# A change to a kernel

A Trainium2 kernel in raw Bass. Each change is traced through the code before it is run; then its result is given, and at the end why.

## The inputs

From the reference program:

~~~python
D_MODEL = 1024
BATCH = 1
SEQ = 256
DEPTH = 2
CTX_LEN = 256
GRID_W = 64
HEAD_DIM = 64
NA_WIDTH = D_MODEL // 2
NA_HEADS = NA_WIDTH // HEAD_DIM
NA_WIN_ROWS = 8
NA_WIN_COLS = 16
NA_QCB = 16
NA_KCB = 32
RW_WIDTH = D_MODEL // 4
RW_HEADS = RW_WIDTH // HEAD_DIM
RW_DECAY_RANK = 64
RW_A_RANK = 64
RW_GATE_RANK = 128
RW_LORA = RW_DECAY_RANK + RW_A_RANK + RW_GATE_RANK
RW_IN = 3 * RW_WIDTH + 2 * RW_LORA
RW_GN_EPS = 64e-5
CV_WIDTH = D_MODEL // 4
CV_CONV_LEN = 31
MIX_WIDTH = NA_WIDTH + RW_WIDTH + CV_WIDTH
IN_WIDTH = 3 * NA_WIDTH + RW_IN + 2 * CV_WIDTH
D_FF = 2816
N_EXPERTS = 8
TOP_K = 2
D_FF_EXPERT = 3584
MOE_BLOCK = 128
N_DENSE_LAYERS = (DEPTH + 1) // 2
N_MOE_LAYERS = DEPTH // 2
RMS_EPS = 1e-6
LN_EPS = 1e-5
D_MIX = D_MODEL
N_Q_HEADS = 8
N_KV_HEADS = 2
GQA_GROUP = N_Q_HEADS // N_KV_HEADS
ATTN_W = N_Q_HEADS * HEAD_DIM
KV_W = N_KV_HEADS * HEAD_DIM
N_SG_HEADS = 4
SG_W = N_SG_HEADS * HEAD_DIM
SG_CHUNK = 128
N_CONV_GROUPS = 4
CONV_K = 3
Q_BLOCK = 128
def setup_inputs(seed=0):
    out = dict(first_inputs(seed))
    for name, value in second_inputs(seed + 1).items():
        if name != "x":
            out[name + "_2"] = value
    return out
def setup_inputs(seed=0):
    import zlib
    import numpy as np
    out = dict(_drawn_inputs(seed))
    spreads = {}
    factors = {'norm1_g': 4.32,
     'na_rpb': 8.0,
     'rw_w2': 3.552,
     'rw_k_k': 3.847,
     'rw_k_a': 3.358,
     'rw_gn_g': 5.64,
     'rw_gn_b': 5.291,
     'cv_dw_b': 4.106,
     'cv_ln_g': 8.0,
     'cv_ln_b': 6.199,
     'norm1_g_2': 3.796,
     'q_norm_g_2': 86.993,
     'k_norm_g_2': 83.574,
     'sg_norm_g_2': 45.24,
     'norm2_g_2': 19.362,
     'norm2_g': 3.282,
     'sg_b_2': 4.489}
    for name, (base, spread) in spreads.items():
        noise = np.random.default_rng([zlib.crc32(name.encode()), seed]).standard_normal(out[name].shape)
        drawn = base * np.exp(spread * noise) if base else spread * noise
        out[name] = jnp.asarray(drawn.astype(out[name].dtype))
    for name, factor in factors.items():
        out[name] = (out[name] * factor).astype(out[name].dtype)
    return out
~~~

## The kernel

This version passes the check below. Parts that the changes do not touch are left out, as marked.

~~~python
from contextlib import ExitStack
import numpy as np
import concourse.bass as bass
from concourse import mybir
F32 = mybir.dt.float32
F32R = mybir.dt.float32r
ACT = mybir.ActivationFunctionType
ALU = mybir.AluOpType
AX = mybir.AxisListType
P = 128
D = 1024
KT = D // P
CTX, LAT = 256, 256
T = CTX + LAT
DH = 64
# ... lines 16 to 18 left out
CV_TAPS, CV_PAD = 31, 15
D_FF, D_FFE, N_EXP = 2816, 3584, 8
# ... lines 21 to 27 left out
FF_UNITS, FFE_UNITS = D_FF // UNIT, D_FFE // UNIT
MOD_PARTS = 6 * D // UNIT
SG_CHUNK = 128
ARENA, GLU_AT, ROOT_AT = 22680, 21536, 22048
# ... lines 32 to 34 left out
for _name, _n in [("norm1_g", 8), ("norm2_g", 8), ("mod_b", 48), ("mu_prev", 10), ("mu_next", 10),
                  ("w0", 4), ("a0", 4), ("k_k", 2), ("k_a", 2), ("r_k", 2), ("gn_g", 2), ("gn_b", 2),
                  ("cv_b", 2), ("cv_g", 2), ("cv_beta", 2), ("cv_w", 2 * CV_TAPS), ("final_g", 8)]:
# ... lines 38 to 58 left out
def constants():
# ... lines 60 to 65 left out
    put("head_sum", (p[:, None] // DH == p[None, :] // DH) * 1.0)
# ... lines 67 to 80 left out
    f = p % DH
    axis, half, freq = f // 32, (f % 32) // 16, f % 16
# ... lines 83 to 87 left out
    put("sin", (np.sin(ang) * np.where(half == 0, -1.0, 1.0)[:, None]).astype(np.float32))
    partner = np.where(half == 0, p + 16, p - 16)
# ... lines 90 to 97 left out
    for at, v in ((EPS_RMS, 1e-6), (EPS_LN, 1e-5), (EPS_GN, 64e-5), (EPS_KK, 1e-12)):
# ... lines 99 to 114 left out
    def at(self, name):
        return self.s.at(self.names.index(name) + 1)
# ... lines 117 to 122 left out
    def at(self, k):
        return max(self.n + k, 0) if isinstance(k, int) else k + self.n
def build(nc, parts, xt_in, ct_in, con_in, par1_in, par2_in, lora_in, gate2_in, router_in, bias_in,
# ... lines 126 to 129 left out
    def S(name):
        if name not in sems:
            sems[name] = Signal(ctx.enter_context(nc.semaphore(name)))
        return sems[name]
# ... lines 134 to 163 left out
        def __init__(self, at=0, buf=None, size=ARENA):
# ... lines 165 to 264 left out
        def __init__(self, cols, at, buf=None):
# ... lines 266 to 277 left out
        def sum(self, pe, k, before=0):
# ... lines 279 to 282 left out
    class Normed:
# ... lines 284 to 297 left out
        def scale(self, dve, k, dst):
# ... lines 299 to 331 left out
        def on_dve(self, dve):
            if not self.inverted:
                self.invert(dve)
            for k in range(KT + 1):
                if k < KT:
                    self.scale(dve, k, hT)
# ... lines 338 to 344 left out
    class Modulation:
        def __init__(self, runs):
# ... lines 347 to 349 left out
            self.copied, self.turned, self.next = S("mod_row_copied"), S("mod_turned"), 0
# ... lines 351 to 359 left out
        def half(self, pe):
            m, quarter = divmod(self.next, 4)
            self.next += 1
# ... lines 363 to 403 left out
    def modulation(runs, ready, x_loaded, late, normed, next_high):
        mod, stat = Modulation(runs), normed.stat
        ahead = Ahead(next_high, 0, 0, count=1)
        @block.sync
        def _(sp):
            load_parts(sp, mod.n)
        @block.tensor
        def _(pe):
# ... lines 412 to 414 left out
            for _ in range(2 * mod.n):
                mod.half(pe)
            mod.last(pe)
        @block.scalar
        def _(act):
# ... lines 420 to 426 left out
            for m in range(mod.n // 2):
                mod.copy(act, m)
# ... lines 429 to 431 left out
        def _(dve):
# ... lines 433 to 444 left out
            mod.store(dve)
# ... lines 446 to 452 left out
    def project(tiles, tokens, which, high, after=None):
# ... lines 454 to 485 left out
        def _(pe):
            freed = {"act": 0, "dve": 0}
            def terms(t, k, wh, wl):
                tile = tiles[t]
                if "tok" in tile:
                    c = slice(tile["tok"] * P, (tile["tok"] + 1) * P)
                    o = bank(t % 8)[:, 0:UNIT]
                    pairs = [(x[:, k, c], w[:, k, :]) for x, w in ((x_high, wh), (x_high, wl), (x_low, wh))]
                else:
                    lo, hi = tile["cols"]
                    c = slice(tile["j"] * P, (tile["j"] + 1) * P)
                    o = bank(t % 8)[:, 0:hi - lo]
                    pairs = [(w[:, k, c], x[:, k, lo:hi]) for w, x in ((wh, x_high), (wh, x_low), (wl, x_high))]
                for n, (left, right) in enumerate(pairs):
                    mm = pe.matmul(o, left, right, start=k == 0 and n == 0, stop=k == KT - 1 and n == 2)
                if k == KT - 1:
                    done = used if closes[t] else ready
                    mm.then_inc(done.h, done.one())
            opening = [t for t in range(len(tiles)) if tiles[t]["part"] == 0]
            wh, wl = (v3(w, KT) for w in take_split_part(pe, high, first, 0))
            for k in range(KT):
                if not isinstance(tokens, Halved):
                    pe.wait_ge(t_low.h, t_low.at(k + 1))
                for t in opening:
                    terms(t, k, wh, wl)
            part = 0
            for t in range(len(opening), len(tiles)):
                if tiles[t]["part"] != part:
                    part = tiles[t]["part"]
                    wh, wl = (v3(w, KT) for w in take_split_part(pe, high, first + part, part))
                if t >= 8:
                    o = tiles[t - 8]["owner"]
                    freed[o] += 1
                    pe.wait_ge(free[o].h, free[o].at(freed[o]))
                for k in range(KT):
                    terms(t, k, wh, wl)
                if after:
                    after(pe, t)
        stream["got"] += n_parts
        def tile_done(t):
            if closes[t]:
                return used.h, first + tiles[t]["part"] + 1
            return ready.h, ready.at(sum(not c for c in closes[:t + 1]))
        return tile_done, free, next_high, next_low
    class Taps:
        def __init__(self, l, glu, lo_seq):
            self.l, self.glu, self.lo_seq, self.next = l, glu, lo_seq, 0
            self.acc = [mixT[:, 6 + i, lo_seq * CTX:T].rearrange("p (s t) -> p s t", t=CTX) for i in range(2)]
        def some(self, dve, count):
            tap, acc = S("cv_tap"), self.acc
            for t in range(self.next, min(self.next + count, CV_TAPS)):
                for i in range(2):
                    src = self.glu[:, i, self.lo_seq:2, t:t + CTX]
                    if t >= 1:
                        dve.wait_ge(tap.h, tap.at(2 * (t - 1) + i + 1))
                    wt = Q1(self.l, "cv_w", 2 * t + i)
                    if t == 0:
                        dve.tensor_scalar(acc[i], src, wt, Q1(self.l, "cv_b", i), ALU.mult, ALU.add).then_inc(tap.h, tap.one())
# ... lines 544 to 550 stand in the diff
        ptr = [v3(a.take(nk_max // P * LAT), nk_max // P) for _ in range(2)]
        st = a.take(2 * 6, 2)
        top = lambda i: st[:, i % 2, 0:2]
        below = lambda i: st[:, i % 2, 2:4]
        total = lambda i: st[:, i % 2, 4:6]
        s_ok, mm_ok, m_ok, e_ok, ri_ok, n_ok, t_ok, c_ok, o_ok, w_ok = (S(f"attn_{x}") for x in (
            "scores", "rowmax", "max", "exp", "inverse", "probs", "probs_turned", "turned_copied", "out", "out_copied"))
        b_ok = S("attn_biased")
        N = len(pairs)
        halves = [slice(0, DH), slice(DH, 2 * DH)]
        score_bank = lambda i, h: bank(2 * (i % 2) + h)
        width = lambda i: len(pairs[i][3]) * P
        @block.sync
        def _(sp):
            load_parts(sp, mod.n)
        @block.tensor
        def _(pe):
            def scores(i):
                tile, qc, kcols = pairs[i][0:3]
                if i >= 2:
                    pe.wait_ge(e_ok.h, e_ok.at(2 * (i - 1)))
                at = 0
                for lo, hi in kcols:
                    for h, hs in enumerate(halves):
                        mm = pe.matmul(score_bank(i, h)[:, at:at + hi - lo], q[hs, tile, qc:qc + P], k[hs, k_tile(tile), lo:hi],
                                       start=True, stop=True)
                    at += hi - lo
                mm.then_inc(s_ok.h, s_ok.one())
            def turn(i):
                for h in range(2):
                    pe.wait_ge(n_ok.h, n_ok.at(2 * i + h + 1))
                    if i:
                        pe.wait_ge(c_ok.h, c_ok.at(2 * (i - 1) + h + 1))
                    for t in range(len(pairs[i][3])):
                        mm = pe.transpose(bank(4 + h)[:, t * P:(t + 1) * P], pr[:, i % 2, h, t * P:(t + 1) * P], C("ident"))
                    mm.then_inc(t_ok.h, t_ok.one())
            def values(g):
                tile, _, _, vt, _, _ = pairs[2 * g]
# ... lines 589 to 591 left out
                for t, tv in enumerate(vt):
                    for h, hs in enumerate(halves):
                        vc = v_col(tile, h)
                        mm = pe.matmul(bank(6)[hs, 0:LAT], v[:, tv, vc:vc + DH], ptr[h][:, t, :],
                                       start=t == 0, stop=t == len(vt) - 1)
                mm.then_inc(o_ok.h, o_ok.one())
            for i in range(N + 3):
                if i < N:
                    scores(i)
                if 1 <= i <= N:
                    mod.half(pe)
                if i >= 3 and (i - 3) % 2:
                    values((i - 3) // 2)
                if 2 <= i <= N + 1:
                    turn(i - 2)
        @block.vector
        def _(dve):
            def tops(i):
                dve.wait_ge(s_ok.h, s_ok.at(i + 1))
                if i >= 2:
                    dve.wait_ge(e_ok.h, e_ok.at(2 * (i - 1)))
                    dve.wait_ge(n_ok.h, n_ok.at(2 * (i - 1)))
                bias = pairs[i][4]
                if bias is not None:
                    for h in range(2):
                        near = score_bank(i, h)[:, 0:LAT]
                        dve.tensor_tensor(near, near, bias[h], ALU.add).then_inc(b_ok.h, b_ok.one())
                    dve.wait_ge(b_ok.h, b_ok.at(2 * (i + 1)))
                for h in range(2):
                    dve.tensor_reduce(top(i)[:, h:h + 1], score_bank(i, h)[:, 0:width(i)], AX.X, ALU.max)\
                        .then_inc(mm_ok.h, mm_ok.one())
                dve.wait_ge(mm_ok.h, mm_ok.at(2 * (i + 1)))
                dve.tensor_scalar(below(i), top(i), -scale, None, ALU.mult).then_inc(m_ok.h, m_ok.one())
            def normalise(i):
                dve.wait_ge(e_ok.h, e_ok.at(2 * (i + 1)))
                dve.reciprocal(top(i), total(i)).then_inc(ri_ok.h, ri_ok.one())
                dve.wait_ge(ri_ok.h, ri_ok.at(i + 1))
                for h in range(2):
                    p_ = pr[:, i % 2, h, 0:width(i)]
                    dve.tensor_scalar(p_, p_, top(i)[:, h:h + 1], None, ALU.mult).then_inc(n_ok.h, n_ok.one())
            def copy_out(g):
                tile, _, _, _, _, oc = pairs[2 * g]
                dve.wait_ge(o_ok.h, o_ok.at(g + 1))
                dve.tensor_copy(mixT[:, tile, oc:oc + LAT], bank(6)[:, 0:LAT]).then_inc(w_ok.h, w_ok.one())
            for i in range(N + 5):
                if i < N:
# ... lines 638 to 643 stand in the diff
        def _(act):
            def exp(i):
                act.wait_ge(m_ok.h, m_ok.at(i + 1))
                if i >= 2:
                    act.wait_ge(t_ok.h, t_ok.at(2 * (i - 1)))
                    act.wait_ge(n_ok.h, n_ok.at(2 * (i - 1)))
                for h in range(2):
                    act.activation(pr[:, i % 2, h, 0:width(i)], score_bank(i, h)[:, 0:width(i)], ACT.Exp,
                                   bias=below(i)[:, h:h + 1], scale=scale, accum_out=total(i)[:, h:h + 1])\
                        .then_inc(e_ok.h, e_ok.one())
            def copy_turned(i):
                g, j, nt = i // 2, i % 2, len(pairs[i][3])
                if g >= 1 and not j:
                    act.wait_ge(o_ok.h, o_ok.at(g))
                for h in range(2):
                    act.wait_ge(t_ok.h, t_ok.at(2 * i + h + 1))
                    act.activation(ptr[h][:, 0:nt, j * P:(j + 1) * P], v3(bank(4 + h)[:, 0:nt * P], nt), ACT.Copy)\
                        .then_inc(c_ok.h, c_ok.one())
            for i in range(N + 2):
                if i < N:
                    exp(i)
                if i >= 2:
                    copy_turned(i - 2)
                if i and i <= N and i % 4 == 0:
                    mod.copy(act, i // 4 - 1)
        end_phase()
    def out_project(cols, next_high_buf, n_parts=4):
        here = (0, cols[1] - cols[0])
        tiles = [dict(part=p, j=j, cols=here, owner="dve") for p in range(n_parts) for j in range(2)]
        stat = Squares(cols, 0)
        added = S("x_residual")
        def after(pe, t):
            if t == 3:
                pe.wait_ge(added.h, added.at(2))
# ... lines 678 to 714 left out
    def feed_forward(kind, n_units, c0, residual, tokens, behind=None, stat=None, next_high=None, taps=None, last=False):
# ... lines 716 to 727 left out
        N = n_units
# ... lines 729 to 756 left out
        def _(pe):
# ... lines 758 to 808 left out
            def body(U, i, times):
                m = 2 + 3 * U
                if U < N - 1:
# ... lines 812 to 820 left out
        def _(act):
            def split(m, i, times):
                if m < 3 * N:
                    split_high(act, high, B + m, m, i, times)
            def body(U, i, times):
                act.wait_ge(used.h, per(i, 6, gate_of(U)))
                act.wait_ge(ac.h, ac.at(per(i, 2, U + 1)))
                if kind == "conv":
                    for h in range(2):
# ... lines 830 to 833 left out
                        for j in range(2):
                            bk = (gate_bank(U), up_bank(U))[h]
                            act.activation(cen[:, U % 2, (2 * h + j) * 256:(2 * h + j + 1) * 256],
                                                  bk[:, j * 256:(j + 1) * 256], ACT.Copy,
                                                  scale=taps(1, 22 * h + 2 * U + j)).then_inc(ce.h, ce.one())
# ... lines 839 to 867 left out
        def _(dve):
            def split(m, i, times):
                if m < 3 * N:
# ... lines 871 to 876 left out
            def body(U, i, times):
# ... lines 878 to 880 left out
                if kind == "conv":
                    for h in range(2):
                        dve.wait_ge(ce.h, ce.at(4 * U + 2 * h + 2))
                        bk = (gate_bank(U), up_bank(U))[h]
                        for side in range(2):
                            if side:
                                dve.wait_ge(tq.h, tq.at(8 * U + 4 * h + 2))
                            for j in range(2):
# ... lines 889 to 891 left out
                                dve.scalar_tensor_tensor(o, q, taps(2 * side, 22 * h + 2 * U + j), o,
# ... lines 893 to 909 left out
            for m in range(KT):
                if m == KT - 2:
                    dve.wait_ge(used.h, B + 3 * N)
# ... lines 913 to 915 left out
        stream["got"] += 3 * N
# ... lines 917 to 919 left out
    def wide_feed_forward(normed, residual, stat, next_high):
# ... lines 921 to 1051 left out
                for s in range(2):
                    ins = residual(s)(dve, m, bank(m)[:, s * CTX:(s + 1) * CTX])
                ins.then_inc(added.h, added.one())
            normed.on_dve(dve)
            split(2)
            for u in range(n_units):
                split(2 * u + 3)
                dve.wait_ge(used.h, B + 2 * u + 2)
                dve.wait_ge(si.h, si.at(u + 1))
                dve.tensor_tensor(hid_pair(u), banks[:, 2048 * ((u + 1) % 2) + 1024:2048 * ((u + 1) % 2) + 2048], sg, ALU.mult)\
                    .then_inc(hp.h, hp.one())
                if u < n_units - 1:
                    split(2 * u + 4)
                if u == n_units - 2:
                    halve(0)
                    halve(1)
            for e in range(2, n_ent):
                halve(e)
                if e == 3:
                    split(first_down + 2)
                if e % 4 == 1:
                    split(first_down + 3 + (e - 5) // 4)
                if n_hid + 1 <= e < n_hid + 5:
                    if e == n_hid + 1:
                        dve.wait_ge(*entry_done(n_hid - 1))
                    put(e - n_hid - 1)
            ahead.split_low(dve)
            for t in range(4):
                if t < 3:
                    dve.wait_ge(y_done.h, y_done.at(t + 1))
                else:
                    dve.wait_ge(used.h, B + n_parts)
                put(4 + t)
        stream["got"] += n_parts
        end_phase()
        stream["ahead"] = 1
    def recurrence(l, us, at, taps, mod, mod_done, mod_here):
        c0 = 0 if l < DEPTH - 1 else CTX
        n, k0, nb = T - c0, c0 // CH, (T - c0) // P
        big, hb = Arena(at), Arena(0, h_buf, KT * T)
        acc, cv_n = taps.acc, (2 - taps.lo_seq) * CTX
        flat = lambda x: x.rearrange("p s t -> p (s t)")
        cvV = Steps(S("cv_step"), ["d0", "d1", "inv", "n0", "n1", "g0", "g1"])
        cvA = Steps(S("cv_act"), ["sq0", "sq1", "root", "o0", "o1"])
        cvP = Steps(S("cv_pe"), ["mean", "var", "inv"])
        zr_at = big.at
        zr = big.take(4 * T * 2).rearrange("p (q c w t) -> p q c w t", q=4, c=NCH, w=2)
        bt, kt = hb.take(4 * T, 4), hb.take(4 * T, 4)
        gg, bon, pc = big.take(4 * T, 4), big.take(2 * T, 2), big.take(4 * NCH, 4)
        bonus = [bon, mixT[:, 4:6, :]]
        tmp_at = big.at
        lora, g2w = big.take(512, 2), big.take(512, 2)
        kk, kd = big.take(2 * T, 2), big.take(2 * T, 2)
        ep, av, en = ([big.take(2 * T, 2) for _ in range(2)] for _ in range(3))
        assert big.at <= GLU_AT
        late_zr = Arena(zr_at + 4 * T)
        tw, sgd = late_zr.take(2 * T, 2), late_zr.take(2 * T, 2)
        few = mixT[:, 4, 0:32]
        kk_root, kk_inv = few[:, 0:16], few[:, 16:32]
        head_cols = C("head_sum").rearrange("p (h f) -> p h f", h=2)[:, :, 0]
        over_head = lambda a: a.broadcast_to((P, DH))
        hs = [slice(0, DH), slice(DH, 2 * DH)]
        r, k, v = us[:, 0:2, :], us[:, 2:4, :], us[:, 4:6, :]
        chunks_of = lambda a: a.rearrange("p h (c t) -> p h c t", t=CH)
        rate = -float(np.exp(-0.5))
        lo_in = S("lora_loaded")
        @block.scalar
        def _(sp):
            sp.dma_start(lora, lora_in[l, :, :].rearrange("p (d n) -> p d n", d=2)).then_inc(lo_in.h, 16)
            sp.dma_start(g2w, gate2_in[l, :, :].rearrange("p (d n) -> p d n", d=2)).then_inc(lo_in.h, 16)
        pairs = [f"{hp}{d}" for d in range(2) for hp in range(2)]
        an = ["tanh0", "tanh1", "sgd0", "sgd1"]
        for d in range(2):
            an += [f"{x}{hp}{d}" for x in ("sw", "a") for hp in range(2)]
        an += ["ka00", "ka10", "root"] + [f"{x}{d}" for d in range(2) for x in ("ep", "pc", "en")]
        an += ["ka01", "ka11", "g0", "g1"]
        vn = ["kk0", "kk1", "sq", "tw0", "tw1", "kkc"] + [f"scan{x}" for x in pairs] + ["shift", "first", "inv"]
# ... lines 1129 to 1138 left out
        def _(pe):
            def fill(quarters):
                for _ in range(quarters):
                    mod.half(pe)
# ... lines 1143 to 1174 left out
        def _(act):
            for d in range(2):
                act.activation(tw[0:64, d, :], us[0:64, 6 + 2 * d, :], ACT.Sigmoid, scale=2.0).then_inc(A_.h, A_.one(f"tanh{d}"))
# ... lines 1178 to 1187 left out
            def key_scale(d):
                act.wait_ge(A_.h, A_.at(f"a1{d}"))
                for hp in range(2):
                    act.activation(kd[:, hp, :], av[d][:, hp, :], ACT.Identity, scale=Q1(l, "k_a", hp),
                                   bias=scal[l][:, 42 + hp:43 + hp]).then_inc(A_.h, A_.one(f"ka{hp}{d}"))
            def decays(d):
                act.wait_ge(V_.h, V_.at(("scan10", "first")[d]))
                act.activation(ep[d], en[d], ACT.Exp, scale=rate).then_inc(A_.h, A_.one(f"ep{d}"))
                edge = CH - 1 if d == 0 else 0
                act.activation(pc[:, 2 * d:2 * d + 2, :], chunks_of(en[d])[:, :, :, edge], ACT.Exp, scale=rate)\
                    .then_inc(A_.h, A_.one(f"pc{d}"))
                act.wait_ge(A_.h, A_.at(f"pc{d}"))
                act.activation(en[d], en[d], ACT.Exp, scale=-rate).then_inc(A_.h, A_.one(f"en{d}"))
# ... lines 1201 to 1204 left out
            mod.copy(act, mod_done)
            decays(0)
            decays(1)
            for m in (1, 2):
                mod.copy(act, mod_done + m)
            act.wait_ge(V_.h, V_.at("k0"))
            key_scale(1)
            mod.copy(act, mod_done + 3)
# ... lines 1213 to 1216 left out
            for m in range(4, mod_here):
                mod.copy(act, mod_done + m)
# ... lines 1219 to 1334 left out
        rest = list(range(mod_done + mod_here, mod.n // 2))
        places = ("p1", "p2", "p3", "p4", "p5", "p6", "p7", "p8")[:4 * len(rest)]
        assert len(places) == 4 * len(rest)
        def fill_pe(pe, g, name):
            if g == 0 and name in places:
                mod.half(pe)
            if g == 1 and name == "p1":
                mod.last(pe)
        def fill_act(act, g, name):
            if g == 0 and name in places[3::4]:
                mod.copy(act, rest[places.index(name) // 4])
        @block.tensor
        def _(pe):
# ... lines 1348 to 1501 left out
                if g:
                    pe.wait_ge(V_.h, V_.at(f"km1_{g}"))
                    outputs(s, 0)
                    rhs(s, 1)
                fill_pe(pe, g, "p4")
                pe.wait_ge(V_.h, V_.at(f"e4_{g}"))
                products(b8(0), LL, E[g % 2])
                products(b8(1), E[g % 2], LL).then_inc(P_.h, P_.one(f"p5_{g}"))
                if g:
                    solve_blocks(s, 1)
                fill_pe(pe, g, "p5")
                pe.wait_ge(V_.h, V_.at(f"nt_{g}"))
                pe.wait_ge(V_.h, V_.at(f"km1_{g}"))
                pe.wait_ge(A_.h, A_.at(f"n_{g}"))
                if g and seen(s):
                    pe.wait_ge(A_.h, A_.at(f"yb0_{s}"))
                products(b8(3), NTb, N1).then_inc(P_.h, P_.one(f"p6_{g}"))
                if g:
                    solve(s, 1)
                fill_pe(pe, g, "p6")
                pe.wait_ge(A_.h, A_.at(f"n2_{g}"))
                pe.wait_ge(V_.h, V_.at(f"int_{g}"))
                products(b8(4), N2, INT_).then_inc(P_.h, P_.one(f"p7_{g}"))
                if g:
                    state(s, 1)
                fill_pe(pe, g, "p7")
                turned((0, 1), 0, lambda h, q, cs: bt[h, q, cs], g).then_inc(P_.h, P_.one(f"bs_{g}"))
                turned((2, 3), 0, lambda h, q, cs: kt[h, q, cs], g).then_inc(P_.h, P_.one(f"ks_{g}"))
                if g:
                    outputs(s, 1)
                pe.wait_ge(V_.h, V_.at(f"g_{g}"))
                pe.wait_ge(A_.h, A_.at(f"ks_{g}"))
                turned((3, 4), 256, lambda h, q, cs: us[h, 4 + q % 2, cs], g).then_inc(P_.h, P_.one(f"vs_{g}"))
                fill_pe(pe, g, "p8")
            for j in range(2):
                rhs(NG - 1, j)
                if not j:
                    pe.wait_ge(S("cv_tap").h, S("cv_tap").at(2 * CV_TAPS))
                    for i in range(2):
                        mm = pe.matmul(bank(3)[:, 0:cv_n], C("mean_cv"), flat(acc[i]), start=i == 0, stop=i == 1)
                    mm.then_inc(cvP.h, cvP.one("mean"))
                fill_pe(pe, NG, f"rhs{j}")
                solve_blocks(NG - 1, j)
                solve(NG - 1, j)
                if not j:
                    for hp in range(2):
                        mm = pe.matmul(bank(hp)[:, 0:n], C("head_sum"), bonus[0][:, hp, c0:T], start=True, stop=True)
                    mm.then_inc(bnP.h, bnP.one("s0"))
                    pe.matmul(bank(2)[:, 0:n], C("head_sum"), bonus[1][:, 0, c0:T], start=True, stop=True)\
                        .then_inc(bnP.h, bnP.one("s1"))
                fill_pe(pe, NG, f"u{j}")
                state(NG - 1, j)
                if not j:
                    pe.wait_ge(cvA.h, cvA.at("sq1"))
                    for b in range(cv_n // P):
                        for i in range(2):
                            mm = pe.matmul(bank(4)[:, b:b + 1], cv_sq[:, i, b * P:(b + 1) * P], C("mean_cv")[:, 0:1],
                                           start=i == 0, stop=i == 1)
                    mm.then_inc(cvP.h, cvP.one("var"))
                else:
                    pe.wait_ge(cvV.h, cvV.at("inv"))
                    for b in range(cv_n // P):
                        mm = pe.matmul(bank(3)[:, b * P:(b + 1) * P], cv_inv[:, b:b + 1].broadcast_to((P, P)), C("ident"),
                                       start=True, stop=True)
                    mm.then_inc(cvP.h, cvP.one("inv"))
                fill_pe(pe, NG, f"dx{j}")
                outputs(NG - 1, j)
                if not j:
                    pe.wait_ge(bnV.h, bnV.at("v00"))
                    pe.matmul(bank(0)[:, 0:n], C("head_sum"), bonus[1][:, 1, c0:T], start=True, stop=True)\
                        .then_inc(bnP.h, bnP.one("s2"))
                fill_pe(pe, NG, f"y{j}")
        @block.scalar
        def _(act):
            def out(name, of, g, b, o):
# ... lines 1577 to 1654 left out
        def _(dve):
# ... lines 1656 to 1690 left out
            for g in range(NG):
                s, rows, e = g - 1, 2 if seen(g) else 1, E[g % 2]
                after(f"dl_{g}")
                mult(dirs(DD), grams, wide("mask_d"), f"d_{g}")
                after(f"zb_{g}")
                for d in range(2):
                    mult(of_dir(DT, d), zr_of(d)[:, :, :, 0, :], per_dir(mdt, d), f"dt{d}_{g}")
                mult(dirs(LL), grams, wide("mask_l"), f"l_{g}")
                own()
                add(e, DT, eye, f"e1_{g}")
                if seen(g):
                    for d in range(2):
                        mult(of_dir(MB[g % 2], d), zr_of(d)[:, :, :, 1, :], per_dir(mzr[:, :, 1, :], d), f"mb{d}_{g}")
                after(f"p1_{g}")
                copy(D2, b8(1), f"d2_{g}")
                after(f"kb0_{g}")
                keys_out(g, 0, rows)
                taps.some(dve, 1)
                after(f"p2_{g}")
                copy(D4, b8(0), f"d4_{g}")
                add(e, b8(2), e, f"e2_{g}")
                after(f"kb1_{g}")
                keys_out(g, 1, rows)
                taps.some(dve, 1)
                after(f"p3_{g}")
                own()
                add(e, b8(1), e, f"e3_{g}")
                if g:
                    state(s, 0)
                taps.some(dve, 1)
                after(f"p4_{g}")
                own()
                add(e, b8(2), e, f"e4_{g}")
                taps.some(dve, 1)
# ... lines 1725 to 1731 stand in the diff
                if g:
                    state(s, 1)
                taps.some(dve, 2)
                if g == 1:
                    mod.store(dve)
            assert taps.next == CV_TAPS
            for j in range(2):
                if not j:
                    dve.wait_ge(cvP.h, cvP.at("mean"))
                    for i in range(2):
                        dve.tensor_tensor(flat(acc[i]), flat(acc[i]), bank(3)[:, 0:cv_n], ALU.subtract)\
                            .then_inc(cvV.h, cvV.one(f"d{i}"))
                if j:
                    dve.wait_ge(cvA.h, cvA.at("root"))
                    dve.reciprocal(cv_inv[:, 0:cv_n // P], cv_root[:, 0:cv_n // P]).then_inc(cvV.h, cvV.one("inv"))
                state(NG - 1, j)
                for hp in range(2):
                    dve.wait_ge(bnP.h, bnP.at("s0" if not j else f"s{1 + hp}"))
                    sums = bank(hp if not j else 2 * (1 - hp))[:, 0:n]
                    dve.tensor_tensor(bonus[j][:, hp, c0:T], sums, v[:, hp, c0:T], ALU.mult).then_inc(bnV.h, bnV.one(f"v{hp}{j}"))
            dve.wait_ge(cvP.h, cvP.at("inv"))
            for i in range(2):
                dve.tensor_tensor(flat(acc[i]), flat(acc[i]), bank(3)[:, 0:cv_n], ALU.mult).then_inc(cvV.h, cvV.one(f"n{i}"))
            for i in range(2):
                dve.wait_ge(cvV.h, cvV.at(f"n{i}"))
                dve.tensor_scalar(flat(acc[i]), flat(acc[i]), Q1(l, "cv_g", i), Q1(l, "cv_beta", i), ALU.mult, ALU.add)\
                    .then_inc(cvV.h, cvV.one(f"g{i}"))
            dve.wait_ge(bnV.h, bnV.at("v11"))
            for d in range(2):
                for hp in range(2):
                    o = bonus[d][:, hp, c0:T]
                    dve.tensor_tensor(o, o, gg[:, 2 * d + hp, c0:T], ALU.mult).then_inc(bnV.h, bnV.one(f"g{hp}{d}"))
            dve.wait_ge(bnV.h, bnV.at("g11"))
            dve.tensor_tensor(bon[:, :, c0:T], bon[:, :, c0:T], bonus[1][:, :, c0:T], ALU.add).then_inc(bnV.h, bnV.one("add"))
        end_phase()
        return Y, gg, bon
    def norm_project(l, sums, cols, gate, next_high_buf):
# ... lines 1769 to 1777 left out
        over_head = lambda a: a.broadcast_to((P, DH))
        hs = [slice(0, DH), slice(DH, 2 * DH)]
# ... lines 1780 to 1862 left out
        def _(act):
# ... lines 1864 to 1870 left out
            def take_root(q):
                act.wait_ge(P_.h, P_.at(f"v{q}"))
                act.activation(gn_root[:, q, 0:2 * nb], bank(4 + q)[:, 0:2 * nb], ACT.Sqrt, bias=eps(EPS_GN), scale=1.0 / DH)\
# ... lines 1874 to 1902 left out
        def _(dve):
# ... lines 1904 to 1909 left out
            def centre(q):
                dve.wait_ge(P_.h, P_.at(f"m{q}"))
                dve.scalar_tensor_tensor(dv[:, q, :], bank(4 + q)[:, 0:n], -1.0 / DH, Y[:, q, lo:hi], ALU.mult, ALU.add)\
# ... lines 1913 to 1977 left out
    def experts(l, normed):
# ... lines 1979 to 1981 left out
        at = a.at
# ... lines 1983 to 2032 left out
        def _(dve):
# ... lines 2034 to 2036 left out
            for k in range(KT):
                normed.scale(dve, k, hT)
# ... lines 2039 to 2106 left out
        N, n_units = N_EXP * FFE_UNITS, FFE_UNITS
        base = stream["put"] - stream["skew"]
# ... lines 2109 to 2112 left out
        down_of = lambda U: 3 * U + 5 if U < N - 1 else 3 * N
# ... lines 2114 to 2143 left out
        def _(sp):
            sp.wait_ge(S("phase_met").h, 4 * phase["n"])
            sp.wait_ge(used.h, stream["put"])
            with sp.Fori(0, passes_of(sp)) as p:
                def load(n, i=None, wait_for=None):
                    if wait_for is not None:
                        sp.wait_ge(x_used.h, wait_for)
                    src = parts[base + n, :, :] if i is None else \
                        parts[bass.ds(i * RING + (base + n), 1), :, :].rearrange("a p n -> p (a n)")
# ... lines 2153 to 2174 left out
        def _(pe):
            with pe.Fori(0, passes_of(pe)) as p:
# ... lines 2177 to 2202 left out
                def down(U, n, i, times):
# ... lines 2204 to 2209 left out
                    for j in range(2):
                        for half in range(2):
                            for g, (h, w) in enumerate(((hid_high, wh), (hid_high, wl), (hid_low, wh))):
                                mm = pe.matmul(bank(4 + half), h[:, U % 2, j * P:(j + 1) * P],
                                               w[:, j, half * 512:(half + 1) * 512],
# ... lines 2215 to 2254 left out
                def body(U, i, times):
                    n = 2 + 3 * U
                    if U < N - 1:
# ... lines 2258 to 2277 left out
        def _(act):
            with act.Fori(0, passes_of(act)) as p:
                def split(m, i):
                    if m < 3 * N:
# ... lines 2282 to 2293 left out
                def sums_out(e):
# ... lines 2295 to 2298 left out
                    act.activation(y_high, banks[:, 4 * 512:6 * 512], ACT.Identity, scale=slot_gate[e % 2]).then_inc(summed.h, 1)
# ... lines 2300 to 2329 left out
        def _(dve):
            keyed = S("key_moved")
            with dve.Fori(0, passes_of(dve)) as p:
# ... lines 2333 to 2342 left out
                def split(m, i):
                    if m < 3 * N:
# ... lines 2345 to 2383 left out
        stream["skew"] -= 3 * N
# ... lines 2385 to 2389 left out
    def mixer_inputs(l, tokens):
# ... lines 2391 to 2394 left out
        glu = Arena(GLU_AT).take(2 * 2 * (CTX + 2 * CV_PAD)).rearrange("p (i s t) -> p i s t", i=2, s=2)
        q, k, v = a.take(4 * T, 4), a.take(4 * T, 4), a.take(4 * T, 4)
        bias = a.take(2 * NA_H * LAT, 2 * NA_H)
        at = a.at
# ... lines 2399 to 2410 left out
        def _(act):
            act.dma_start(bias, bias_in[l, :, :].rearrange("p (q k) -> p q k", k=LAT)).then_inc(b_in.h, 16)
            for t in range(len(tiles)):
                bk = bank(t % 8)
                act.wait_ge(*tile_done(t))
                if t < 4:
                    act.activation(q[:, t, first:T], bk[:, 0:T - first], ACT.Copy, scale=DH ** -0.5).then_inc(free["act"].h, free["act"].one())
# ... lines 2418 to 2422 left out
                elif t < 26:
                    act.activation(us[:, t - 16, :], bk, ACT.Copy, scale=scal[l][:, 32 + t - 16:33 + t - 16]).then_inc(own_part.h, own_part.one())
# ... lines 2425 to 2434 left out
                    m = C(name).rearrange("p (o k) -> p o k", o=1).broadcast_to((P, NA_H * 4, 64))
                    pool.tensor_tensor(bh, bh, m, op).then_inc(b_ok.h, b_ok.one())
        @block.vector
        def _(dve):
            own_pad = S("conv_pad")
            for s in range(2):
                dve.memset(glu[:, :, s, 0:CV_PAD], 0.0).then_inc(own_pad.h, own_pad.one())
                dve.memset(glu[:, :, s, CV_PAD + CTX:], 0.0).then_inc(own_pad.h, own_pad.one())
            side = S("shift_side")
            for t in range(16):
                next_low(dve, t)
            for t in range(16, 26):
                i = t - 16
                dve.wait_ge(own_part.h, own_part.at(i + 1))
                u3, p3 = (x.rearrange("p (s t) -> p s t", s=2) for x in (us[:, i, :], bank(t % 8)))
                dve.scalar_tensor_tensor(u3[:, :, 1:CTX], p3[:, :, 0:CTX - 1], Q1(l, "mu_prev", i), u3[:, :, 1:CTX],
                                                  ALU.mult, ALU.add).then_inc(side.h, side.one())
                dve.wait_ge(side.h, side.at(i + 1))
                dve.scalar_tensor_tensor(u3[:, :, 0:CTX - 1], p3[:, :, 1:CTX], Q1(l, "mu_next", i),
                                                         u3[:, :, 0:CTX - 1], ALU.mult, ALU.add).then_inc(free["dve"].h, free["dve"].one())
                next_low(dve, t)
            for t in range(28, 30):
                i = t - 28
                dve.wait_ge(*tile_done(t))
                dve.wait_ge(free["act"].h, free["act"].at(18))
                ns = (T - first) // CTX
                dve.tensor_tensor(glu[:, i, 2 - ns:2, CV_PAD:CV_PAD + CTX],
                                                  bank(t % 8)[:, 0:T - first].rearrange("p (s t) -> p s t", s=ns),
                                                  gate[:, i, first:T].rearrange("p (s t) -> p s t", s=ns), ALU.mult).then_inc(free["dve"].h, free["dve"].one())
        end_phase()
        stream["ahead"] = 0
        pairs = [(tile, CTX + t * P, [(CTX, T), (0, CTX)], [2, 3, 0, 1],
                  [bias[:, t * NA_H + 2 * tile + h, :] for h in range(2)], CTX) for tile in range(NA_H // 2) for t in range(2)]
        if ctx_out:
# ... lines 2469 to 2475 stand in the diff
        a = Arena()
        qk, v = a.take(5 * LAT, 5), a.take(2 * P, 2)
        sv, su, cb, cc = (a.take(2 * LAT, 2) for _ in range(4))
        cx = a.take(2 * (LAT + 2), 2)
        qn, sq, sd, sn = a.take(5 * LAT, 5), a.take(7 * LAT, 7), a.take(LAT), a.take(2 * LAT, 2)
        vnt, sgw, sgb, cv = a.take(2 * 2 * P, 2), a.take(4 * P, 4), a.take(P), a.take(2 * LAT, 2)
        root_of, inv_of = a.take(20, 10), a.take(20, 10)
        pr = a.take(4 * LAT).rearrange("p (r h k) -> p r h k", r=2, h=2)
        ptr = a.take(4 * LAT).rearrange("p (h t k) -> p h t k", h=2, t=2)
        st = a.take(2 * 6, 2)
        top, below, total = (lambda i: st[:, i % 2, 0:2]), (lambda i: st[:, i % 2, 2:4]), (lambda i: st[:, i % 2, 4:6])
        assert a.at <= 12288
        lo, hi = CTX, T
        high, ahead, depth = second_high, stream["ahead"], 3
        first, n_parts, n_tiles = stream["got"], 8, 17
        _, x_high, x_low = halves_of["h"]
        part_of = [0, 0, 1, 1, 2, 2, 2] + [3 + t // 2 for t in range(10)]
        closes = [t == n_tiles - 1 or part_of[t + 1] != part_of[t] for t in range(n_tiles)]
        tile_bank = lambda t: bank(6 + t % 2)
        ready, copied, crossed = S("tile_ready"), S("m2_copied"), S("m2_crossed")
        s_in, pad = S("gating_loaded"), S("conv_pad")
        head_cols = C("head_sum").rearrange("p (h f) -> p h f", h=2)[:, :, 0]
        hs = [slice(0, DH), slice(DH, 2 * DH)]
        squared, summed, rooted, inverse, spread = (S(f"m2_{x}") for x in ("squared", "summed", "rooted", "inverse", "spread"))
        normal, swapped, turning, g_mean, g_root, g_inv, g_norm, g_turned, g_copied, g_mixed, g_out, taps, c_out = (
            S(f"m2_{x}") for x in ("normal", "swapped", "rotation", "g_mean", "g_root", "g_inv", "g_norm", "g_turned", "g_copied",
                                   "g_mixed", "g_out", "taps", "c_out"))
        s_ok, mm_ok, m_ok, e_ok, ri_ok, n_ok, t_ok, c_ok, o_ok, w_ok = (S(f"attn_{x}") for x in (
            "scores", "rowmax", "max", "exp", "inverse", "probs", "probs_turned", "turned_copied", "out", "out_copied"))
        N = 8
        score_bank = lambda i, h: bank(2 * ((i + 1) % 2) + h)
        two = lambda x: x.rearrange("p (o t) -> p o t", o=1).broadcast_to((P, 2, LAT))
        couple = lambda x, i: x[:, 2 * i:2 * i + 2, :]
        r_high, r_low = S("m2_row_high"), S("m2_row_low")
# ... lines 2510 to 2520 left out
        def _(pe):
            weights = {}
            def terms(t, k):
# ... lines 2524 to 2528 left out
                if t in (5, 6):
                    c = slice((t - 3) * P, (t - 2) * P)
                    pairs = [(x[:, k, c], w[:, k, :]) for x, w in ((x_high, wh), (x_high, wl), (x_low, wh))]
                else:
                    j = t % 2 if t < 5 else (t + 1) % 2
                    c = slice(j * P, (j + 1) * P)
                    pairs = [(w[:, k, c], x[:, k, lo:hi]) for w, x in ((wh, x_high), (wh, x_low), (wl, x_high))]
                for n, (left, right) in enumerate(pairs):
# ... lines 2537 to 2551 left out
            def spread_out():
                pe.wait_ge(inverse.h, inverse.at(1))
                for t in (4, 0, 1, 2, 3):
                    o = bank(2)[:, 0:LAT] if t == 4 else bank(t // 2)[:, (t % 2) * LAT:(t % 2 + 1) * LAT]
                    for b in range(2):
                        for j, h in enumerate(hs):
                            one = inv_of[:, 2 * t + b, j:j + 1].broadcast_to((P, DH))
# ... lines 2559 to 2581 left out
            def gate_mix():
                pe.wait_ge(g_copied.h, g_copied.at(1))
                pe.wait_ge(s_in.h, 32 * (l + 1))
                for h in range(4):
                    for c in range(2):
                        o = bank(5)[hs[h % 2], (h // 2) * LAT + c * P:(h // 2) * LAT + (c + 1) * P]
                        pe.matmul(o, vnt[:, c, h * DH:(h + 1) * DH], sgw[:, h, :], start=True, stop=False)
                        at = CON["sel"][0] + h * P
                        mm = pe.matmul(o, con[0:4, at:at + DH], sgb[0:4, :], start=False, stop=True)
# ... lines 2591 to 2608 left out
            def values(g):
# ... lines 2610 to 2614 left out
                for t in range(2):
                    for h, part in enumerate(hs):
                        mm = pe.matmul(bank(5)[part, 0:LAT], v[:, t, h * DH:(h + 1) * DH], ptr[:, h, t, :], start=t == 0, stop=t == 1)
# ... lines 2618 to 2634 left out
            for i in range(N + 3):
                if i < N:
# ... lines 2637 to 2643 left out
                if 2 <= i <= N + 1:
# ... lines 2645 to 2649 left out
        def _(act):
# ... lines 2651 to 2672 left out
            def exp(i):
# ... lines 2674 to 2676 left out
                for h in range(2):
                    act.activation(pr[:, i % 2, h, :], score_bank(i, h)[:, 0:LAT], ACT.Exp, bias=below(i)[:, h:h + 1],
                                   scale=DH ** -0.5, accum_out=total(i)[:, h:h + 1]).then_inc(e_ok.h, e_ok.one())
# ... lines 2680 to 2694 left out
            act.activation(root_of, v3(bank(4)[:, 0:20], 10), ACT.Sqrt, bias=eps(EPS_RMS), scale=1.0 / DH)\
# ... lines 2696 to 2701 left out
            for i in range(N + 2):
                if i < N:
# ... lines 2704 to 2721 left out
        def _(dve):
# ... lines 2723 to 2750 left out
            def tops(i):
# ... lines 2752 to 2758 left out
                dve.tensor_scalar(below(i), top(i), -DH ** -0.5, None, ALU.mult).then_inc(m_ok.h, m_ok.one())
# ... lines 2760 to 2794 left out
            for i in range(N + 5):
                if i < N:
                    tops(i)
                if 1 <= i <= N:
# ... lines 2799 to 2805 left out
                if i >= 5 and i % 2 and (i - 5) // 2 < N // 2 - 1:
# ... lines 2807 to 2819 left out
                if 8 <= i <= 10:
                    tap = i - 8
                    dve.wait_ge(crossed.h, crossed.at(2))
                    dve.wait_ge(pad.h, pad.m)
                    if tap:
                        dve.wait_ge(taps.h, taps.at(2 * tap))
                    for j in range(2):
                        w, x = Q2(l, "conv_w", 2 * tap + j), cx[:, j, tap:tap + LAT]
                        ins = dve.tensor_scalar(cv[:, j, :], x, w, None, ALU.mult) if tap == 0 else \
                            dve.scalar_tensor_tensor(cv[:, j, :], x, w, cv[:, j, :], ALU.mult, ALU.add)
                        ins.then_inc(taps.h, taps.one())
                if i == 11:
                    dve.wait_ge(taps.h, taps.at(6))
# ... lines 2833 to 2839 left out
                    copy_out(N // 2 - 1)
# ... lines 2841 to 2870 left out
    def final_norm(next_high):
# ... lines 2872 to 2878 left out
        def _(act):
            def gained_square(k):
                act.activation(gained[:, k, :], xT[:, k, CTX:T], ACT.Square, scale=gain(k)).then_inc(g_sq.h, g_sq.one())
# ... lines 2882 to 2942 left out
    for l in range(DEPTH):
# ... lines 2944 to 2949 left out
        feed_forward("conv", FF_UNITS, CTX, gated(False, 1), normed, stat=stat, next_high=second_high if stat else None,
                     taps=lambda tap, t, l=l: Q2(l, "ffn_w", 44 * tap + t), last=stat is None)
# ... lines 2952 to 2982 left out
def kernel(**i):
# ... lines 2984 to 2987 left out
    mod = [list(cols_of(w)) for w in i["mod_w"]]
    parts += mod[0][:8]
    for l in range(DEPTH):
# ... lines 2991 to 2993 left out
        parts += mod[0][8:] + mod[1][:8] if l == 0 else mod[1][8:]
# ... lines 2995 to 2998 left out
        else:
            j = l // 2
            pairs = [pairs_of(i["moe_w_gate"][j, e], i["moe_w_up"][j, e]) for e in range(N_EXP)]
            parts += ff_parts([p for e in range(N_EXP) for p in pairs[e][0]], [p for e in range(N_EXP) for p in pairs[e][1]],
                              [p for e in range(N_EXP) for p in rows_of(i["moe_w_down"][j, e])])
    for l in range(DEPTH):
        w = i["w_in_2"][l]
        heads = [h * DH + f for t in range(4) for h in (t, t + 4) for f in range(DH)]
# ... lines 3007 to 3051 left out
~~~

## The check

Each version is built for the chip and then run in the instruction-level simulator with its race detector on. The run must end, and the outputs must be finite and agree with the reference within bounds. A version can fail by a data race, a semaphore race, a deadlock, NaN or inf, wrong values, a read of memory that it has not written, or a refusal by the build. The simulator fills memory that was never written with NaN and refuses most reads of bytes that still belong to an earlier tile.

## Change 1, to the kernel above

~~~diff
--- before.py
+++ after.py
@@ -544,7 +544,7 @@
                     else:
                         dve.scalar_tensor_tensor(acc[i], src, wt, acc[i], ALU.mult, ALU.add).then_inc(tap.h, tap.one())
             self.next = min(self.next + count, CV_TAPS)
-    def attention(pairs, q, k, v, scale, k_tile, v_col, at, mod):
+    def attention(pairs, q, k, v, scale, k_tile, v_col, at, mod, taps=None):
         a = Arena(at)
         nk_max = max(len(u[3]) for u in pairs) * P
         pr = a.take(4 * nk_max).rearrange("p (r h k) -> p r h k", r=2, h=2)
@@ -638,6 +638,8 @@
                     tops(i)
                 if 1 <= i <= N:
                     normalise(i - 1)
+                if taps and i < N and i % (N // 8) == 0:
+                    taps.some(dve, 1)
                 if i >= 4 and i % 2 and (i - 5) // 2 < N // 2 and i >= 5:
                     copy_out((i - 5) // 2)
         @block.scalar
@@ -1725,7 +1727,6 @@
                 after(f"p5_{g}")
                 copy(NTb, b8(0), f"nt_{g}")
                 add(INT_, b8(0), eye, f"int_{g}")
-                taps.some(dve, 2)
                 after(f"p7_{g}")
                 own()
                 add(GG_, b8(4), INT_, f"g_{g}")
@@ -2469,7 +2470,7 @@
             pairs += [(tile, t * P, [(0, CTX)], [0, 1], None, 0) for tile in range(NA_H // 2) for t in range(2)]
         taps = Taps(l, glu, 0 if ctx_out else 1)
         mod = Modulation([(0, 16, 48), (1, 0, 16)] if l == 0 else [(1, 16, 48)])
-        attention(pairs, q, k, v, 1.0, lambda tile: tile, lambda tile, half: tile * P + half * DH, at, mod)
+        attention(pairs, q, k, v, 1.0, lambda tile: tile, lambda tile, half: tile * P + half * DH, at, mod, taps)
         return recurrence(l, us, 10 * T, taps, mod, len(pairs) // 4, 6 if l == 0 else 5)
     second_high = Arena(12288).take_split(3 * PART, 3)
     def second_mixers(l, tokens, close):
~~~

### Trace

1. The hunks in order.
 - `attention(...)` gains `taps=None`; a signature only.
 - The DVE loop of `attention` gains `taps.some(dve, 1)` when `i < N and i % (N // 8) == 0`. It touches `mixT[:, 6 + i, ...]`, `glu`, the `cv_w` and `cv_b` scalars, and semaphore `cv_tap`.
 - The recurrence's DVE loop loses `taps.some(dve, 2)` after `int_{g}`.
 - The call passes `taps`, created two lines above the call.

2. Tap count. `assert taps.next == CV_TAPS` follows the group loop, and CV_TAPS is 31. Printed calls per group before the change: 1 (after `keys_out(g, 0, rows)`), 1 (after `keys_out(g, 1, rows)`), 1 (after p3), 1 (after p4), 2 (removed), 2 (last), so 8. Lines 1725 to 1731 stand in the diff and hold only the removed call. After the change there are 6 per group. `some` clamps with `min(..., CV_TAPS)`, so a surplus is harmless and a deficit trips the assert.

3. NG is on a left-out line. The old code had to reach 31 with 8 per group, so NG >= 4 if the printed calls are all. Attention now contributes: `pairs` has 2 * (NA_H // 2) entries, NA_H being 8 heads, so N = 8; with `ctx_out` another 8, N = 16. N // 8 is 1 or 2; the hits are i = 0..7 or i = 0, 2, ..., 14. Both give 8 taps. With NG = 4: 8 + 24 = 32 >= 31. The count reaches 31 and the assert holds; a larger NG only adds slack.

4. Does the reference output depend on when a tap runs? `Taps.next` is Python state, advanced while instructions are traced. Attention's DVE body is traced before recurrence's, and the same object goes to both. Tap t=0 writes `acc[i]` from `src` with the bias; later taps accumulate. Each tap occurs once, in order.

5. Is `glu` complete when tap 0 runs? The DVE writes the pads by memset and the middle by `tensor_tensor` in `mixer_inputs`, then `end_phase()` precedes the `attention` call. Its body is left out; the recurrence relied on later phase ends. The experts' load wait `sp.wait_ge(S("phase_met").h, 4 * phase["n"])` shows that phases meet on a semaphore. Attention's own reads of `q`, `k`, `v`, written by other engines in that phase, carry no printed wait either, so the boundary covers this order.

6. Are the `glu` bytes overwritten by attention's arena? `glu` is at GLU_AT = 21536 with 2 * 2 * 286 = 1144 columns, ending at 22680 = ARENA. Attention allocates from `at`, after q, k, v (3 * 4 * 512 = 6144), `bias` (2 * 8 * 256 = 4096) and whatever `a` took before. The call's `10 * T` = 5120 suggests `us` first: 5120 + 6144 + 4096 = 15360. Then pr = 4 * nk_max with nk_max = 4 * 128 = 512, so 2048; ptr = 2 * 4 * 256 = 2048; st = 12. The end is 19468, below 21536. ROOT_AT = 22048 lies inside `glu`: a writer of that root scratch during attention would damage it, but the printed attention body has no such write, and `glu` had to survive attention before the change too.

7. Does `acc` collide with attention's output? `acc` is `mixT[:, 6]` and `mixT[:, 7]`. `copy_out` writes `mixT[:, tile, ...]` with tile in 0..3. Disjoint. `few` and `bonus` use rows 4 and 5. Does anything in attention still read rows 6 and 7 of mixT? None of the printed attention lines does; an earlier phase's reader is cut off by `end_phase()`. Modulation's row buffers are left out, though `mod.half` and `mod.copy` also run in recurrence beside the accumulating taps, so they coexist with `acc`.

8. Semaphore `cv_tap`. For t >= 1 the wait is `tap.at(2 * (t - 1) + i + 1)`; tap 1, i = 0 waits for 1, i = 1 for 2; tap 8 opens in recurrence at 15. `tap.at` is `k + self.n` or clamped, with `self.n` a base. Does `end_phase()` between attention and recurrence move the base? If it did, `tap.at(15)` in the next phase would be wrong. Lines 117 to 122 and `end_phase` are left out. `one()` appears to count increments through the Signal, and its base's update point is not printed. The evidence: `b_in`, `lo_in`, `s_in` use absolute per-layer counts (`32 * (l + 1)`), while `attn_*` semaphores are reused by the second mixer with `at` counting from 1, so the base must be rebased somewhere between phases.

9. Following that rebase: `s_ok.at(i + 1)` restarts at 1 in each layer's attention, and `attn_scores` serves `second_mixers` too. `S(name)` returns the same cached Signal, so calling `S` does not rebase. The common printed event separating uses is `end_phase()`. `cv_tap` was used in one phase before, and now spans two. If `end_phase` absorbs all counts into `n`, then after attention's 16 increments the base is 16; recurrence's tap 8 waits for 16 + 15 = 31, while only 16 increments have happened. DVE then waits on its own later increments and never proceeds.

10. A second cross-check: `free[o].at(freed[o])` in `project` restarts `freed` at 0 per call, and `pad.m` in `second_mixers` reads a separate field of `conv_pad`, apparently the cumulative total. `dve.wait_ge(pad.h, pad.m)` uses the absolute count for increments made possibly in an earlier phase, which agrees with two fields: `m` running, `n` the phase base. The PE's `S("cv_tap").at(2 * CV_TAPS)` = 62 is also relative to the base: with 16 absorbed it asks for 78 against 62 ever made.

11. Other neighbours: attention's taps read and write SBUF only, legal for DVE with a per-partition scalar. Removing the two taps strips no wait; `after(f"p7_{g}")` and `own()` remain.

12. Forecast: addresses, counts and operands close. The fault is the phase-relative count of `cv_tap` across `end_phase()`; recurrence's first tap waits for 31 of 16, and DVE stops for ever. The rebase body is unseen, but the reuse of `attn_*` counts from 1 in each layer supports it.

Verdict before the run: it deadlocks (chance of passing: 17 in 100).

### Result

The version deadlocked.

~~~text
DeadlockException: Deadlock detected!
simulate(): machine quiescent with 24 timeline(s) still parked — deadlock:
  core 0 I-2720: parked on SemWait { wait: SyncWait { sync_type: semaphore, id: 161, ant_name: Some("rc_dve"), wait_mode: sem_ge_imm, wait_value: Some(11), wait_reg: None }, receive_overhead_ns: 12 }
  core 0 I-4567: parked on SemWait { wait: SyncWait { sync_type: semaphore, id: 160, ant_name: Some("rc_pe"), wait_mode: sem_ge_imm, wait_value: Some(7), wait_reg: None }, receive_overhead_ns: 8 }
  core 0 I-4730: parked on SemWait { wait: SyncWait { sync_type: semaphore, id: 150, ant_name: Some("cv_tap"), wait_mode: sem_ge_imm, wait_value: Some(31), wait_reg: None }, receive_overhead_ns: 7 }
[cut]
~~~

## Trying a fix

Steps 8 to 10 found this fault. I-4730 waits for `cv_tap` at 31, which is 16 + 15. A repair can keep one base for both phases, in `some` and in PE's `S("cv_tap").at(2 * CV_TAPS)`; the shared `Taps` object can carry it.

~~~diff
--- before.py
+++ after.py
@@ -531,4 +531,5 @@
         def __init__(self, l, glu, lo_seq):
             self.l, self.glu, self.lo_seq, self.next = l, glu, lo_seq, 0
+            self.start = S("cv_tap").n
             self.acc = [mixT[:, 6 + i, lo_seq * CTX:T].rearrange("p (s t) -> p s t", t=CTX) for i in range(2)]
         def some(self, dve, count):
@@ -538,5 +539,5 @@
                     src = self.glu[:, i, self.lo_seq:2, t:t + CTX]
                     if t >= 1:
-                        dve.wait_ge(tap.h, tap.at(2 * (t - 1) + i + 1))
+                        dve.wait_ge(tap.h, self.start + 2 * (t - 1) + i + 1)
                     wt = Q1(self.l, "cv_w", 2 * t + i)
                     if t == 0:
@@ -1539,5 +1540,5 @@
                 rhs(NG - 1, j)
                 if not j:
-                    pe.wait_ge(S("cv_tap").h, S("cv_tap").at(2 * CV_TAPS))
+                    pe.wait_ge(S("cv_tap").h, taps.start + 2 * CV_TAPS)
                     for i in range(2):
                         mm = pe.matmul(bank(3)[:, 0:cv_n], C("mean_cv"), flat(acc[i]), start=i == 0, stop=i == 1)
~~~

`Taps` is built after the `end_phase()` of the projection and before `attention`, so the saved base is 0 in the first layer and likely 62 in the second. Tap 8 then waits for 15 of 16 increments, and PE for 62 above the base. The risks are an unseen writer of `glu` or of rows 6 and 7 of `mixT` during attention, and a left-out wait on `cv_tap`; nothing printed points to either. Chance of passing: 87 in 100.

The patched version passed the check.

The run confirms that waits counted from one saved base let the taps span both phases; the patched version was not run on a chip. It cures the fault: only wait values change, and it gives up no overlap and no part of the change. The run did not test the `some` hunk and the PE hunk separately.

## Why change 1 failed

`at(self, k)` returns `max(self.n + k, 0)` for an integer, so a wait built with it is relative to `n`. When `n` moves is not printed; the message's value fits a base that the end of the attention phase advanced. Before the change all 31 taps ran in one phase, so the numbering and the base began together. A chip would hang as well (not run): the Trainium skill's page on debugging hangs lists unsatisfiable semaphore waits as a cause.

The trace in hindsight. The forecast was right, and steps 9 and 10 decided it. Step 10's 78 against 62 recounts: the failing version also held a PE wait that could not be met, and the patched version changes it too.

Step 2 is false in "hold only the removed call": those seven lines also hold two `after` calls, a `copy`, two `add` calls and `own()`. The tap counts, 8 before and 6 after, stand.

Step 11 is false in "strips no wait": the removed `taps.some(dve, 2)` carried its own `cv_tap` waits, which left with it. They are there for the taps, and `after(f"p7_{g}")` and `own()` do remain, so nothing followed from it.

Step 8's absolute counts for `b_in` and `lo_in` are unsupported: only `s_in` has a printed `32 * (l + 1)` wait. Steps 5, 8 and 9 rested on the left-out `end_phase`, and step 3 on the left-out NG. The failing run's message bears out the rebase.

To carry over. When part of a semaphore-numbered sequence moves into another phase, check whether its wait counts are relative to a base that the phase end advances, and recount the consumer's final wait as well.
